# A change to a kernel

A Trainium2 kernel in Tile for eight cores. Each change is traced through the code before it is run; then its result is given, and at the end why.

## The inputs

From the reference program:

~~~python
D_MODEL = 2048
BATCH = 1
SEQ = 256
DEPTH = 1
CHUNK = 64
PLE_DIM = 256
EPS = 1e-6
GLA_HEADS = 4
GLA_DK = D_MODEL // (2 * GLA_HEADS)
GLA_DV = D_MODEL // GLA_HEADS
GLA_LOWRANK = 16
GLA_TAU = 16.0
DN_HEADS = 16
DN_DK = D_MODEL // DN_HEADS
DN_DV = D_MODEL // DN_HEADS
DN_CONV = 4
D_FF = 4 * D_MODEL
GLA_QK = GLA_HEADS * GLA_DK
GLA_V = GLA_HEADS * GLA_DV
DN_QK = DN_HEADS * DN_DK
DN_V = DN_HEADS * DN_DV
DN_QKV = 2 * DN_QK + DN_V
IN_SPLITS = (GLA_QK, GLA_QK, GLA_V, GLA_V, GLA_LOWRANK, DN_QKV, DN_V, DN_HEADS, DN_HEADS, D_MODEL, D_MODEL)
D_IN = 2 * GLA_QK + 2 * GLA_V + GLA_LOWRANK + DN_QKV + DN_V + 2 * DN_HEADS + 2 * D_MODEL
kernel_name = "hybrid_gla_gated_deltanet_block"
_first_inputs = setup_float32
~~~

The reference program's inputs, by name, type and shape, before any split over the cores:

~~~text
x: bfloat16 [1, 256, 2048]
p: bfloat16 [1, 1, 256, 256]
g_mix: bfloat16 [1, 2048]
w_in: bfloat16 [1, 2048, 18480]
gla_w2: bfloat16 [1, 16, 1024]
gla_b: bfloat16 [1, 1024]
gla_norm: bfloat16 [1, 512]
dn_conv: bfloat16 [1, 4, 6144]
dn_a_log: bfloat16 [1, 16]
dn_dt_bias: bfloat16 [1, 16]
dn_norm: bfloat16 [1, 128]
w_out: bfloat16 [1, 2048, 2048]
g_mlp: bfloat16 [1, 2048]
w_up: bfloat16 [1, 2048, 8192]
w_down: bfloat16 [1, 8192, 2048]
g_ple: bfloat16 [1, 2048]
w_ple_gate: bfloat16 [1, 2048, 2048]
w_ple_proj: bfloat16 [1, 256, 2048]
g_final: bfloat16 [2048]
~~~

## The kernel

This version passes the check below. Parts that the changes do not touch are left out, as marked.

~~~python
import numpy as np
import concourse.bass as bass
from concourse import mybir
A = mybir.AluOpType
AF = mybir.ActivationFunctionType
F32 = mybir.dt.float32
F16 = mybir.dt.float16
BF = mybir.dt.bfloat16
AX = ("core_a", "core_b", "hbm")
PAIR = ("core_a", "core_b")
# ... lines 11 to 23 stand in the diff
        "g_ple": (None, AX),
        "g_final": (AX,),
        "dn_a_log": (None, AX),
        "dn_dt_bias": (None, AX),
        "gla_w2": (None, None, PAIR),
# ... lines 29 to 37 left out
        ((i // 32 == j // 32) & (i // 16 != j // 16)).astype(np.float32),
        ((i // 64 == j // 64) & (i // 32 != j // 32)).astype(np.float32),
        (i // 64 != j // 64).astype(np.float32),
    ]
    return np.concatenate(parts, axis=1).astype(np.float16)
# ... lines 43 to 49 stand in the diff
    V, S, G, T = nc.vector, nc.scalar, nc.gpsimd, nc.tensor
    def kt(shape, dt, name):
        return keep.tile(shape, dt, name=name)
    def wt(shape, dt, tag, bufs=None):
        return work.tile(shape, dt, name=tag, tag=tag, bufs=bufs)
    def wslot(shape):
        return wts.tile(shape, BF, name="w", tag="w")
    def big(shape, dt):
        return wts.tile(shape, dt, name="w", tag="w")
    def m2(shape, dt):
        return keep.tile(shape, dt, name="m2", tag="m2", bufs=6)
    def pa(shape=(128, 2, 256), dt=F32):
        return pacc.tile(list(shape), dt, name="acc", tag="acc")
    def ps(shape, dt=F32):
        return psm.tile(list(shape), dt, name="sm", tag="sm")
    S.preload_act_table_set("natural_log_exp_and_others")
    gall = [kt([8, 128], F32, f"gall{b}") for b in range(2)]
# ... lines 67 to 87 stand in the diff
    V.memset(hT[:, 0, 0:1], 0.0)
    for b in range(2):
        nc.sync.dma_start(out=xs[:, b, :], in_=x[b * 128:(b + 1) * 128, :])
    grow = kt([16, 128], BF, "grow")
    S.dma_start(out=grow[:], in_=ins["g_mix"][0].rearrange("(k p) -> k p", p=128))
    glabr = kt([2, 128], BF, "glabr")
    S.dma_start(out=glabr[:], in_=ins["gla_b"][0].rearrange("(k p) -> k p", p=128))
    w2 = kt([16, 256], BF, "w2")
    S.dma_start(out=w2[:], in_=ins["gla_w2"][0])
    dtb = kt([128, 2], BF, "dtb")
    S.dma_start(out=dtb[:], in_=ins["dn_dt_bias"][0:1, :].to_broadcast([128, 2]))
# ... lines 99 to 101 left out
    G.memset(id32[:], 0.0)
    G.affine_select(out=id32[:], in_=id32[:], compare_op=A.not_equal, fill=1.0, base=0, pattern=[[-1, 128]], channel_multiplier=1)
    id16 = kt([128, 128], F16, "id16")
    V.tensor_copy(id16[:], id32[:])
    idb = kt([128, 128], BF, "idb")
    V.tensor_copy(idb[:], id32[:])
    w_in = ins["w_in"][0]
# ... lines 109 to 116 stand in the diff
    def small(shape, name, src, dt=BF, dst=None):
        t = kt(shape, dt, name)
        nc.sync.dma_start(out=t[:], in_=src)
        return t
    crow = kt([12, 256], BF, "crow")
    for part in range(3):
        nc.sync.dma_start(out=crow[part * 4:part * 4 + 4, :], in_=ins["dn_conv"][0][:, bass.ds(pid * 256 + part * 2048, 256)])
    load_w("dk", C_DQ + 2048)
    wsm = kt([128, 16, 48], BF, "wsm")
# ... lines 126 to 136 stand in the diff
    vrow = kt([7, 128], BF, "vrow")
    nc.sync.dma_start(out=vrow[4:6, :],
                      in_=ins["gla_norm"][0:1, bass.ds((pid % 2) * 256, 256)].rearrange("a (k p) -> (a k) p", p=128))
# ... lines 140 to 166 stand in the diff
    V.memset(ones32[:], 1.0)
    epsc = kt([128, 4], F32, "epsc")
    V.memset(epsc[:, 0:1], EPS)
    V.memset(epsc[:, 1:2], 1.0)
    V.memset(epsc[:, 2:3], -0.5 * float(np.log(128.0)))
# ... lines 172 to 174 left out
    pgm = ps([128, 16], BF)
    T.transpose(pgm[:], grow[:], idb[0:16, 0:16])
    gmix = kt([128, 16], F32, "gmix")
    V.tensor_copy(gmix[:], pgm[:])
    junk = [wt([128, 1024], BF, "ke") for i in range(2)]
# ... lines 180 to 182 left out
    for b in range(2):
        S.activation(junk[0][:], xs[:, b, 0:1024], AF.Square, scale=2048.0 ** -0.5, accum_out=ss0[:, b, 0:1])
# ... lines 185 to 188 left out
        for q in range(4):
# ... lines 190 to 193 left out
            hs = slice(b * 128, b * 128 + 128)
# ... lines 195 to 211 left out
    pgb_ = ps([128, 2], BF)
    T.transpose(pgb_[:], glabr[:], idb[0:2, 0:2])
    glab = kt([128, 2], F32, "glab")
    V.tensor_copy(glab[:], pgb_[:])
    P = _Plan({"acc": 4, "mis": 4, "zc": 2, "cv": 2, "f4": 6, "hw": 4, "mm": 3})
    def acc_t(shape):
        return P.tile("acc", lambda: pacc.tile(list(shape), F32, name="acc", tag="acc"))
    def mis_t(shape, dt=F32):
        return P.tile("mis", lambda: psm.tile(list(shape), dt, name="sm", tag="sm"))
    def wk_t(pool, shape, dt=F32):
        n = {"zc": 2, "cv": 2, "f4": 6, "hw": 4}[pool]
        return P.tile(pool, lambda: work.tile(list(shape), dt, name=pool, tag=pool, bufs=n))
    def mm(n, cnt=1, fp32=False):
        return cnt * max(n / 1950.0 * (4 if fp32 else 1), 0.02)
    def ac(n, ps_=False, ap=False):
# ... lines 227 to 233 stand in the diff
        for t in range(2):
            acc = acc_t([128, 256])
            res.append(acc)
            for k0 in range(0, 16, 2):
                def fn(t=t, acc=acc, k0=k0):
                    for k in range(k0, k0 + 2):
                        if rows:
# ... lines 241 to 247 stand in the diff
    for b in range(2):
        def fn(b=b):
            for k in range(16):
                T.matmul(psml()[:, b, :], hT[:, k, b * 128:(b + 1) * 128], wsm[:, k, :], start=(k == 0), stop=(k == 15))
        P.op("T", 0.35, fn, r=["hT"], w=[psml], at=AT_["sm"], boost=30)
    sm = kt([128, 2, 20], F32, "smp")
    def fn():
        V.tensor_copy(sm[:, :, 0:16], psml()[:, :, 0:16])
        V.tensor_copy(sm[:, :, 16:18], psml()[:, :, bass.ds(vpid * 2 + 16, 2)])
        V.tensor_copy(sm[:, :, 18:20], psml()[:, :, bass.ds(vpid * 2 + 32, 2)])
    P.op("V", 0.3, fn, r=[psml], w=["sm"])
# ... lines 259 to 263 left out
    P.op("V", 0.07, lambda: V.tensor_tensor(av[:], sm[:, :, 16:18], dtb[:].unsqueeze(1).to_broadcast([128, 2, 2]), A.add), r=["sm"], w=["av"])
    P.op("V", 0.07, lambda: V.tensor_scalar(be[:], sm[:, :, 18:20], -LIM, None, A.max), r=["sm"], w=["be"])
# ... lines 266 to 269 left out
    P.op("V", 0.07, lambda: V.scalar_tensor_tensor(sp[:], av[:], 0.0, sp[:], A.max, A.add), r=["av"], w=["sp"])
    P.op("V", 0.07, lambda: V.scalar_tensor_tensor(gt[:], sp[:], -1.0, ea[:].unsqueeze(1).to_broadcast([128, 2, 2]), A.mult, A.mult), r=["sp", "ea"], w=["gt"])
# ... lines 272 to 275 left out
    def fn():
        T.matmul(pgc()[:, 0, :], U32[:, 0:128], gt[:, 0, :], start=True, stop=True)
        T.matmul(pgc()[:, 1, :], U32[:, 128:256], gt[:, 0, :], start=True, stop=False)
        T.matmul(pgc()[:, 1, :], U32[:, 0:128], gt[:, 1, :], start=False, stop=True)
    P.op("T", 0.3, fn, r=["gt"], w=[pgc], at=15.5)
    gcol = kt([128, 2, 2], F32, "gcol")
    P.op("V", 0.07, lambda: V.tensor_copy(gcol[:], pgc()[:]), r=[pgc], w=["gcol"])
    E16 = [[kt([128, 256 - 128 * b], F16, f"E{hd}{b}") for b in range(2)] for hd in range(2)]
    for hd in range(2):
        pgb = mis_t([128, 256])
        def fn(hd=hd, pgb=pgb):
            T.matmul(pgb()[:, 0:128], gt[:, 0, hd:hd + 1].to_broadcast([128, 128]), U32[:, 0:128], start=True, stop=True)
            T.matmul(pgb()[:, 128:256], gt[:, 0, hd:hd + 1].to_broadcast([128, 128]), U32[:, 128:256], start=True, stop=False)
            T.matmul(pgb()[:, 128:256], gt[:, 1, hd:hd + 1].to_broadcast([128, 128]), U32[:, 0:128], start=False, stop=True)
# ... lines 290 to 293 left out
            P.op("V", dv(W, ap=True), lambda d=d, W=W, pgb=pgb, b=b, hd=hd: V.tensor_scalar(d()[:, 0:W], pgb()[:, 128 * b:256], gcol[:, b, hd:hd + 1], 0.0, A.subtract, A.min), r=[pgb, "gcol"], w=[d])
            P.op("S", ac(W), lambda d=d, W=W: S.activation(d()[:, 0:W], d()[:, 0:W], AF.Exp), w=[d])
            P.op("G", 0.15 + W * 0.0019, lambda d=d, W=W, b=b, hd=hd: G.tensor_tensor(E16[hd][b][:], d()[:, 0:W], INCL[:, 0:W], A.mult), r=[d], w=[f"E{hd}{b}"], at=15.5)
    lrT = kt([16, 256], F16, "lrT")
    plr = mis_t([16, 256])
    def fn():
        for b in range(2):
            T.transpose(plr()[:, b * 128:(b + 1) * 128], sm[:, b, 0:16], id32[:])
    P.op("T", 0.35, fn, r=["sm"], w=[plr])
    P.op("V", 0.33, lambda: V.tensor_copy(lrT[:], plr()[:]), r=[plr], w=["lrT"])
# ... lines 304 to 313 left out
        P.op("V", dv(256, ap=True), lambda pf=pf, mn=mn, t=t: V.tensor_scalar(mn()[:], pf()[:], glab[:, t:t + 1], 0.0, A.add, A.min), r=[pf], w=[mn])
        P.op("S", ac(256), lambda lg=lg: S.activation(lg()[:], lg()[:], AF.Exp, scale=-1.0), w=[lg])
        P.op("S", ac(256, ap=True), lambda lg=lg: S.activation(lg()[:], lg()[:], AF.Ln, bias=one_ap), w=[lg, "ln"])
        P.op("V", 0.58, lambda lg=lg, mn=mn, t=t: V.tensor_tensor_scan(cum[:, t, :], mn()[:], lg()[:], 0.0, A.add, A.subtract), r=[lg, mn], w=[("cum", t)])
        def fn(t=t):
            V.tensor_scalar(refn[:, t, :, 0], mid[:, t, :, 31], -1.0 / 16, None, A.mult)
            V.tensor_scalar(refn[:, t, :, 1], mid[:, t, :, 31], 1.0 / 16, None, A.mult)
        P.op("V", 0.2, fn, r=[("cum", t)], w=[("refn", t)])
        def fn(t=t):
            for n in range(4):
                S.activation(qe[t]()[:, n * 64:(n + 1) * 64], cum[:, t, n * 64:(n + 1) * 64], AF.Exp, bias=refn[:, t, n, 0:1], scale=1.0 / 16)
# ... lines 325 to 329 left out
            def fn(t=t):
                V.memset(zc[t]()[:, 0:3], 0.0)
# ... lines 332 to 335 left out
                P.op("V", dv(256, ap=True), lambda t=t, tap=tap: V.scalar_tensor_tensor(c[t]()[:], zc[t]()[:, tap:tap + 256], cw[:, t, part * 4 + tap:part * 4 + tap + 1], c[t]()[:], A.mult, A.add), r=[zc[t]], w=[c[t]])
# ... lines 337 to 344 left out
    for hd in range(2):
        e = wk_t("f4", [128, 256])
        c = ck[hd]
        P.op("V", dv(256, True), lambda e=e, c=c: V.tensor_scalar(e()[:], c()[:], -LIM, None, A.max), r=[c], w=[e])
# ... lines 349 to 351 left out
        P.op("V", dv(256), lambda e=e, c=c, hd=hd: V.tensor_tensor(kf[:, hd, :], c()[:], e()[:], A.mult), r=[e, c], w=[("kf", hd)])
# ... lines 353 to 355 left out
        def fn(pks=pks, ksq=ksq):
            for b in range(2):
                T.matmul(pks()[:, b:b + 1], ksq()[:, b * 128:(b + 1) * 128], onesb[:, 0:1], start=True, stop=True)
# ... lines 359 to 361 left out
        P.op("V", 0.07, lambda hd=hd: V.tensor_tensor(wk[:, :, hd], rk[:, :, hd], be[:, :, hd], A.mult), r=[("rk", hd), "be"], w=[("wk", hd)])
        P.op("V", 0.07, lambda hd=hd: V.tensor_scalar(nrk[:, :, hd], rk[:, :, hd], -1.0, None, A.mult), r=[("rk", hd)], w=[("nrk", hd)])
        pbw = mis_t([128, 256])
        def fn(pbw=pbw, hd=hd):
            for b in range(2):
                T.matmul(pbw()[:, b * 128:(b + 1) * 128], wk[:, b, hd:hd + 1].to_broadcast([128, 128]), id16[:], start=True, stop=True)
        P.op("T", mm(128, 2), fn, r=[("wk", hd)], w=[pbw])
        P.op("V", dv(256), lambda pbw=pbw, hd=hd: V.tensor_tensor(kb[:, hd, :], kf[:, hd, :], pbw()[:], A.mult), r=[pbw, ("kf", hd)], w=[("kb", hd)])
# ... lines 370 to 373 left out
            P.op("V", dv(W, ap=True), lambda pk=pk, b=b, hd=hd, W=W: V.scalar_tensor_tensor(NT[b][:, hd, :], pk()[:, 0:W], nrk[:, b, hd:hd + 1], E16[hd][b][:], A.mult, A.mult), r=[pk, ("nrk", hd), f"E{hd}{b}"], w=[(f"NT{b}", hd)])
# ... lines 375 to 381 left out
        def fn():
            for hd in range(2):
                T.matmul(p()[:, hd, 0, :], l0(hd), r0_(hd), start=True, stop=True)
                T.matmul(p()[:, hd, 1, :], l1(hd), r1_(hd), start=True, stop=True)
# ... lines 386 to 393 left out
        P.op("V", dv(256, True), lambda Pm=Pm, b=b: V.tensor_tensor(Pm()[:, :, 1, :], NT[b][:, :, 0:128], BD16.unsqueeze(1).to_broadcast([128, 2, 128]), A.mult), r=[f"NT{b}"], w=[(Pm, 1)])
        pt = mis_t([128, 2, 128], F16)
        def fn(pt=pt, Pm=Pm):
            for hd in range(2):
                T.transpose(pt()[:, hd, :], Pm()[:, hd, 1, :], id16[:])
# ... lines 399 to 401 left out
            P.op("G", 0.62, lambda b=b, l=l: G.tensor_tensor(OFFT[b][l][:], NT[b][:, :, 0:128], OFFM[l].unsqueeze(1).to_broadcast([128, 2, 128]), A.mult), r=[f"NT{b}"], w=[f"off{b}{l}"])
        P.op("V", dv(512, True), lambda Pm=Pm, X=X: V.tensor_tensor(X()[:], Pm()[:], I4, A.add), r=[Pm], w=[X])
# ... lines 404 to 415 left out
                P.op("V", dv(512), lambda X2=X2, X=X, px=px: V.tensor_tensor(X2()[:], px()[:], X()[:], A.add), r=[px, X], w=[X2])
                st[b][1] = X2
    for l in range(3):
        for b in range(2):
            X = st[b][1]
            py = mis_t([128, 2, 128])
            def fn(py=py, X=X, b=b, l=l):
                for hd in range(2):
                    T.matmul(py()[:, hd, :], OFFT[b][l][:, hd, :], X()[:, hd, 0, :], start=True, stop=True)
# ... lines 425 to 430 left out
                P.op("V", dv(512), lambda X2=X2, X=X, px=px: V.tensor_tensor(X2()[:], px()[:], X()[:], A.add), r=[px, X], w=[X2])
# ... lines 432 to 434 left out
                def fn(px=px, Y=Y, X=X):
                    for hd in range(2):
                        T.matmul(px()[:, hd, :], Y()[:, hd, :], X()[:, hd, 1, :], start=True, stop=True)
                P.op("T", mm(128, 2), fn, r=[X, Y], w=[px])
                XI = kt([128, 2, 128], F16, f"XI{b}")
                P.op("V", dv(256), lambda XI=XI, px=px, X=X: V.tensor_tensor(XI[:], px()[:], X()[:, :, 1, :], A.add), r=[px, X], w=[f"XI{b}"])
# ... lines 441 to 444 left out
        P.op("V", dv(256), lambda: V.scalar_tensor_tensor(out[:, t, :], e()[:], 1.0, c()[:], A.add, A.mult), r=[e, c], w=[(key, t)])
# ... lines 446 to 450 left out
    for hd in range(2):
# ... lines 452 to 457 left out
            P.op("V", dv(W, ap=True), lambda pq=pq, b=b, hd=hd, W=W: V.scalar_tensor_tensor(PT[b][:, hd, :], pq()[:, 0:W], rk[:, b, hd:hd + 1], E16[hd][b][:], A.mult, A.mult), r=[pq, ("rk", hd), f"E{hd}{b}"], w=[(f"PT{b}", hd)])
# ... lines 459 to 462 left out
    for hd in range(2):
        silu2(cv_[hd], vf, "vf", hd)
        pvr = mis_t([128, 2, 128], F16)
        def fn(hd=hd, pvr=pvr):
            for b in range(2):
                T.transpose(pvr()[:, b, :], vf[:, hd, b * 128:(b + 1) * 128], id16[:])
# ... lines 469 to 474 left out
    P.op("V", 0.07, lambda: V.tensor_copy(vcol[:], pv()[:]), r=[pv], w=["vcol"])
    gmlp, gple, glan, dnn = vcol[:, 0:2], vcol[:, 2:4], vcol[:, 4:6], vcol[:, 6:7]
    gmx = kt([128, 2], F32, "gmx")
    nn = kt([128, 3], F32, "nn")
    P.op("V", 0.75, lambda: V.tensor_reduce(gmx[:, 0:1], nrm[:], axis=mybir.AxisListType.X, op=A.max, apply_absolute_value=True), w=["gmx"], at=37.0)
    def fn():
        V.tensor_scalar(gmx[:, 0:1], gmx[:, 0:1], 1e-30, None, A.max)
        V.reciprocal(gmx[:, 1:2], gmx[:, 0:1])
        V.tensor_scalar(nn[:, 0:2], glan, gmx[:, 1:2], 0.25, A.mult, A.mult)
        V.tensor_scalar(nn[:, 2:3], dnn, gmx[:, 1:2], 0.25, A.mult, A.mult)
# ... lines 485 to 495 left out
        P.op("V", dv(256), lambda t=t: V.scalar_tensor_tensor(qin[:, t, :], qkl[t][:, bass.ds(vq, 1), :].rearrange("p o f -> p (o f)"), 1.0 / 16, qe[t]()[:], A.mult, A.mult), r=["qkl", qe[t]], w=[("qin", t)])
        P.op("V", 0.2, lambda t=t: V.tensor_copy(gks[:, t, :], qkl[t][:, bass.ds(vq + 1, 1), :].rearrange("p o f -> p (o f)")), r=["qkl"], w=[("gks", t)])
# ... lines 498 to 503 left out
            P.op("V", dv(W), lambda ke=ke, n=n, t=t, W=W: V.tensor_tensor(kin[n][:, t, :], ke()[:, 0:W], gks[:, t, 0:W], A.mult), r=[ke, ("gks", t)], w=[(f"kin{n}", t)])
    agv = proj("gv", rows=True)
    gv = kt([128, 2, 256], F16, "gv")
# ... lines 507 to 514 left out
            def fn(psc=psc, n=n, b=b, r=r):
                for t in range(2):
                    T.matmul(psc()[0:r, :], kin[n][:, t, b * 128:b * 128 + r], qin[:, t, n * 64:(n + 1) * 64], start=(t == 0), stop=(t == 1))
# ... lines 518 to 521 left out
                P.op("V", 0.14, lambda psc=psc, n=n, b=b, r=r: V.tensor_tensor(AT[0:r, b, n * 64:(n + 1) * 64], psc()[0:r, :], U32[0:r, (n % 2) * 64:(n % 2) * 64 + 64], A.mult), r=[psc], w=[("AT", n)])
# ... lines 523 to 526 left out
    for h in range(2):
        hs = slice(h * 128, h * 128 + 128)
        pog = mis_t([128, 2, 128])
        def fn(pog=pog, h=h, hs=hs):
            for t in range(2):
                for b in range(h + 1):
                    T.matmul(pog()[:, t, :], gv[:, b, t * 128:(t + 1) * 128], AT[:, b, hs], start=(b == 0), stop=(b == h))
        P.op("T", mm(128, 2 * (h + 1)), fn, r=["gv"] + [("AT", n) for n in range(2 * h, 2 * h + 2)], w=[pog])
        gsq = wk_t("hw", [128, 2, 128], BF)
        P.op("S", ac(256, True), lambda gsq=gsq, pog=pog: S.activation(gsq()[:], pog()[:], AF.Square), r=[pog], w=[gsq])
        P.op("V", dv(256), lambda pog=pog, hs=hs: V.tensor_copy(og[:, :, hs], pog()[:]), r=[pog], w=[("og", h)])
        pgs = mis_t([1, 128])
        def fn(pgs=pgs, gsq=gsq):
            for t in range(2):
                T.matmul(pgs()[:], onesb[:, 0:1], gsq()[:, t, :], start=(t == 0), stop=(t == 1))
# ... lines 542 to 548 stand in the diff
        P.op("V", 0.07, lambda rg=rg, pgn=pgn: V.tensor_scalar(rg[:], pgn()[:], 1.0 / 512, EPS, A.mult, A.add), r=[pgn], w=[f"rg{h}"])
        P.op("G", 0.5, lambda rg=rg: G.tensor_tensor(rg[:], rg[:], epsc[:, 3:4], A.pow), w=[f"rg{h}"])
        prg = mis_t([128, 128])
        P.op("T", 0.27, lambda rg=rg, prg=prg: T.matmul(prg()[:], rg[:].to_broadcast([128, 128]), id32[:], start=True, stop=True), r=[f"rg{h}"], w=[prg])
        for t in range(2):
            P.op("V", 0.26, lambda t=t, hs=hs, prg=prg: V.scalar_tensor_tensor(og[:, t, hs], og[:, t, hs], nn[:, t:t + 1], prg()[:], A.mult, A.mult), r=[prg, "nn"], w=[("og", h)])
    vn = [kt([128, 2, 128], F16, f"vn{b}") for b in range(2)]
    rhs2 = kt([128, 2, 128], F16, "rhs2")
    def pair(out, l, r_, rd):
        def fn():
            for hd in range(2):
                T.matmul(out()[:, hd, :], l(hd), r_(hd), start=True, stop=True)
        P.op("T", mm(128, 2), fn, r=rd, w=[out])
    p1, p2, p3 = (mis_t([128, 2, 128]) for _ in range(3))
    pair(p1, lambda hd: XT[0][:, hd, :], lambda hd: vr[:, hd, 0, :], ["XI0", "vr"])
    P.op("V", dv(256), lambda: V.tensor_copy(vn[0][:], p1()[:]), r=[p1], w=["vn0"])
    pair(p2, lambda hd: NT[0][:, hd, 128:256], lambda hd: vn[0][:, hd, :], ["NT0", "vn0"])
    P.op("V", dv(256), lambda: V.tensor_tensor(rhs2[:], p2()[:], vr[:, :, 1, :], A.add), r=[p2, "vr"], w=["rhs2"])
    pair(p3, lambda hd: XT[1][:, hd, :], lambda hd: rhs2[:, hd, :], ["XI1", "rhs2"])
    P.op("V", dv(256), lambda: V.tensor_copy(vn[1][:], p3()[:]), r=[p3], w=["vn1"])
    for h in range(2):
        hs = slice(h * 128, h * 128 + 128)
        pod = mis_t([128, 2, 128])
        def fn(pod=pod, h=h, hs=hs):
            for hd in range(2):
                T.matmul(pod()[:, hd, :], vn[0][:, hd, :], PT[0][:, hd, hs], start=True, stop=(h == 0))
                if h:
                    T.matmul(pod()[:, hd, :], vn[1][:, hd, :], PT[1][:, hd, :], start=False, stop=True)
# ... lines 577 to 581 left out
        def fn(pn=pn, osq=osq, hs=hs):
            for hd in range(2):
                T.matmul(pn()[:, hd:hd + 1], osq()[:, hd, :], onesb[:, 0:1], start=True, stop=False)
                T.matmul(pn()[:, hd:hd + 1], qsq[:, hd, hs], onesb[:, 0:1], start=False, stop=True)
        P.op("T", 0.08, fn, r=[osq, "qsq"], w=[pn])
        rd = kt([128, 2], F32, f"rd{h}")
        P.op("V", 0.07, lambda rd=rd, pn=pn: V.tensor_scalar(rd[:], pn()[:], 128.0 * EPS * EPS, None, A.add), r=[pn], w=[f"rd{h}"])
        P.op("G", 0.67, lambda rd=rd: G.tensor_tensor(rd[:], rd[:], epsc[:, 3:4].to_broadcast([128, 2]), A.pow), w=[f"rd{h}"])
        prd = mis_t([128, 2, 128])
        def fn(prd=prd, rd=rd):
            for hd in range(2):
                T.matmul(prd()[:, hd, :], rd[:, hd:hd + 1].to_broadcast([128, 128]), id32[:], start=True, stop=True)
        P.op("T", 0.53, fn, r=[f"rd{h}"], w=[prd])
        P.op("V", dv(256, ap=True), lambda prd=prd, hs=hs: V.scalar_tensor_tensor(od[:, :, hs], od[:, :, hs], nn[:, 2:3], prd()[:], A.mult, A.mult), r=[prd, "nn"], w=[("od", h)])
    mx = [kt([128, 2, 128], F16, f"mx{h}") for h in range(2)]
    for h in range(2):
        hs = slice(h * 128, h * 128 + 128)
        terms = []
        for sname, gname, o, ok in (("z", "gb", od, "od"), ("gg", "ga", og, "og")):
            accs = []
            for name in (sname, gname):
                acc = acc_t([128, 2, 128])
                accs.append(acc)
                w = wtile[name]
                for t in range(2):
                    for k0 in range(0, 16, 4):
# ... lines 608 to 614 stand in the diff
            P.op("V", dv(256), lambda e2=e2, p=accs[0], m_=m_: V.scalar_tensor_tensor(m_()[:], e2()[:], 1.0, p()[:], A.add, A.mult), r=[e2, accs[0]], w=[m_])
            P.op("V", dv(256), lambda m_=m_, o=o, hs=hs: V.tensor_tensor(m_()[:], m_()[:], o[:, :, hs], A.mult), r=[(ok, h)], w=[m_])
            P.op("S", ac(256, True), lambda e1=e1, p=accs[1]: S.activation(e1()[:], p()[:], AF.Tanh, scale=0.5), r=[accs[1], "ln"], w=[e1])
            P.op("V", dv(256), lambda e1=e1, m_=m_: V.scalar_tensor_tensor(m_()[:], e1()[:], 1.0, m_()[:], A.add, A.mult), r=[e1], w=[m_])
            terms.append(m_)
        P.op("V", dv(256), lambda a=terms[0], b=terms[1], h=h: V.tensor_tensor(mx[h][:], a()[:], b()[:], A.add), r=terms, w=[f"mx{h}"])
        P.op("G", 0.1, lambda h=h: send((mall[h], mx[h][:].rearrange("p t s -> p (t s)"), "R p f -> S p R f", "repeat"))(), r=[f"mx{h}"], w=[f"mall{h}", "send"], boost=5 - 5 * h, after=2.5)
    xoT = kt([128, 2, 256], BF, "xoT")
    xog = m2([128, 2, 256], F32)
    V.memset(xog[:, 0, 0:1], 0.0)
    gg2 = kt([128, 2], F32, "gg2")
    P.op("V", 0.07, lambda: V.tensor_scalar(gg2[:], gmlp, gmx[:, 0:1], None, A.mult), r=["vcol", "nn"], w=["gg2"])
    for t in range(2):
        px = mis_t([128, 256], BF)
        def fn(t=t, px=px):
            for b in range(2):
                T.transpose(px()[:, b * 128:(b + 1) * 128], xo[:, b, t * 128:(t + 1) * 128], idb[:])
        P.op("T", mm(128, 2), fn, w=[px], at=44.0)
# ... lines 633 to 635 left out
    for t in range(2):
        px = mis_t([128, 256], BF)
        def fn(t=t, px=px):
            for b in range(2):
                T.transpose(px()[:, b * 128:(b + 1) * 128], pp[:, b, t * 128:(t + 1) * 128], idb[:])
        P.op("T", mm(128, 2), fn, w=[px], at=48.0)
        P.op("S", ac(256, True), lambda t=t, px=px: S.copy(ppT[:, t, :], px()[:]), r=[px], w=[("ppT", t)])
# ... lines 643 to 646 left out
    for b in range(2):
        px = mis_t([128, 256])
        def fn(b=b, px=px):
            for k in range(2):
                T.matmul(px()[:], ppT[:, k, b * 128:(b + 1) * 128], wpj[:, k, :], start=(k == 0), stop=(k == 1))
        P.op("T", mm(256, 2), fn, r=["ppT"], w=[px], at=52.0)
        P.op("S", ac(256, True), lambda b=b, px=px: S.activation(prj[:, b, :], px()[:], AF.Copy, scale=0.5), r=[px], w=[("prj", b)])
        P.op("G", 0.75, lambda b=b: G.tensor_tensor(prg_[:, b, :], prj[:, b, :], gfb[:], A.mult), r=[("prj", b)], w=[("prg", b)], at=75.0)
    x2 = m2([128, 2, 256], F32)
    x2g = m2([128, 2, 256], F32)
    x3 = m2([128, 2, 256], F32)
# ... lines 658 to 670 stand in the diff
        pss = mis_t([1, 128])
        def fn():
            for t in range(2):
                T.matmul(pss()[:], onesb[:, 0:1], sq()[:, t, :], start=(t == 0), stop=(t == 1))
# ... lines 675 to 681 stand in the diff
        for t in range(2):
            for k0 in range(0, 16, 4):
                def fn(t=t, k0=k0, pw=pw, h=h):
# ... lines 685 to 702 stand in the diff
        P.op("T", 0.05, lambda h=h, prc=prc: T.matmul(prc()[:], s2[h][:], ones32[:, 0:1], start=True, stop=True), r=[f"s2{h}"], w=[prc])
        P.op("V", 0.07, lambda r2c=r2c, prc=prc: V.tensor_scalar(r2c[:], prc()[:], 1.0 / 2048, EPS, A.mult, A.add), r=[prc], w=[f"r2c{h}"])
        P.op("G", 0.5, lambda r2c=r2c: G.tensor_tensor(r2c[:], r2c[:], epsc[:, 3:4], A.pow), w=[f"r2c{h}"])
        pr2 = mis_t([128, 128])
        P.op("T", 0.27, lambda r2c=r2c, pr2=pr2: T.matmul(pr2()[:], r2c[:].to_broadcast([128, 128]), id32[:], start=True, stop=True), r=[f"r2c{h}"], w=[pr2])
        P.op("V", 0.2, lambda h=h, pr2=pr2: V.tensor_copy(r2[h][:], pr2()[:]), r=[pr2], w=[f"r2{h}"])
        for m in range(4):
            pu = acc_t([128, 2, 128])
            for t in range(2):
                for k0 in range(0, 16, 4):
# ... lines 713 to 749 stand in the diff
            for t in range(2):
                T.transpose(px()[:, t * 128:(t + 1) * 128], x3[:, t, hs], id32[:])
        P.op("T", 0.37, fn, r=[("x3", h)], w=[px])
        P.op("V", dv(256), lambda h=h, px=px: V.tensor_tensor(x3r[h][:], px()[:], prj[:, h, :], A.add), r=[px, ("prj", h)], w=[f"x3r{h}"])
        P.op("V", dv(256), lambda h=h: V.tensor_tensor(x3g[h][:], x3r[h][:], gfb[:], A.mult), r=[f"x3r{h}"], w=[f"x3g{h}"])
        pr3 = mis_t([128, 1])
        r3 = kt([128, 1], F32, f"r3{h}")
        P.op("T", 0.05, lambda h=h, pr3=pr3: T.matmul(pr3()[:], s3[h][:], ones32[:, 0:1], start=True, stop=True), r=[f"s3{h}"], w=[pr3])
        P.op("V", 0.07, lambda r3=r3, pr3=pr3: V.tensor_scalar(r3[:], pr3()[:], 4.0 / 2048, 4.0 * EPS, A.mult, A.add), r=[pr3], w=[f"r3{h}"])
        P.op("G", 0.5, lambda r3=r3: G.tensor_tensor(r3[:], r3[:], epsc[:, 3:4], A.pow), w=[f"r3{h}"])
        pgt = acc_t([128, 256])
# ... lines 761 to 768 stand in the diff
            dum = kt([128, 1], F32, "dum")
            P.op("S", 1.4, lambda: S.activation(dum[:], epsc[:, 1:2], AF.Ln), r=[e], w=["dum"], boost=-2)
        fin = kt([128, 256], BF, f"fin{h}")
        fss = kt([128, 1], F32, f"fss{h}")
# ... lines 773 to 783 stand in the diff
            P.op("S", 0.19, lambda r4=r4: S.activation(r4[:], r4[:], AF.Ln, bias=eps_ap, scale=1.0 / 2048), r=["dum"], w=[f"r4{h}"])
            P.op("S", 0.1, lambda r4=r4: S.activation(r4[:], r4[:], AF.Exp, scale=-0.5), w=[f"r4{h}"])
        else:
            P.op("V", 0.07, lambda r4=r4: V.tensor_scalar(r4[:], r4[:], 1.0 / 2048, EPS, A.mult, A.add), w=[f"r4{h}"])
# ... lines 788 to 799 stand in the diff
class _Tile:
    def __init__(self, pool, make):
        self.pool, self.make, self.obj, self.left, self.live = pool, make, None, 0, False
    def __call__(self):
        if self.obj is None:
            self.obj = self.make()
# ... lines 806 to 808 left out
class _Plan:
    def __init__(self, caps):
        self.caps, self.ops, self.seen, self.known = dict(caps), [], {}, {"hT", "wd0"}
    def tile(self, pool, make):
        return _Tile(pool, make)
    def op(self, eng, dur, fn, r=(), w=(), at=0.0, boost=0.0, after=0.0):
        o = _Op()
        o.eng, o.dur, o.fn, o.at, o.boost, o.after = eng, dur, fn, at, boost, after
        o.preds, o.succs, o.tiles = set(), set(), set()
        for keys, wr in ((r, False), (w, True)):
            for k in keys:
                base, sub = k if isinstance(k, tuple) else (k, None)
                if isinstance(base, _Tile):
                    o.tiles.add(base)
                if not wr and not isinstance(base, _Tile) and base not in self.seen and base not in self.known:
                    raise KeyError(base)
                hist = self.seen.setdefault(base, [])
                for p, psub, pw in hist:
                    if p is not o and (wr or pw) and (sub is None or psub is None or sub == psub):
                        o.preds.add(p)
                hist.append((o, sub, wr))
        for t in o.tiles:
            t.left += 1
        for p in o.preds:
            p.succs.add(o)
        o.idx = len(self.ops)
        self.ops.append(o)
        return o
    def lat(self, p, o):
        return p.after + ((0.0 if p.eng == "T" else 0.08) if p.eng == o.eng else 0.14)
    def run(self, start):
# ... lines 840 to 844 left out
        for o in self.ops:
            o.wait, o.rt = len(o.preds), o.at
# ... lines 847 to 849 left out
        while left:
            best = None
            for e, cand in todo.items():
                for o in cand:
# ... lines 854 to 862 left out
                    key = (round(max(rt, t[e]), 3), -o.prio, o.idx)
                    if best is None or key < best[0]:
                        best = (key, o, rt)
            _, o, rt = best
# ... lines 867 to 893 left out
~~~

## The check

Each version is built for the chip and then run in the instruction-level simulator with its race detector on. The run must end, and the outputs must be finite and agree with the reference within bounds. A version can fail by a data race, a semaphore race, a deadlock, NaN or inf, wrong values, a read of memory that it has not written, or a refusal by the build. The simulator fills memory that was never written with NaN and refuses most reads of bytes that still belong to an earlier tile. Tile gives a tile its slot at its first write; tiles of one tag take their slots in the order in which the code first writes them, while other ready work may be reordered; a deadlock over slots is found when the kernel is built.

## Change 1, to the kernel above

~~~diff
--- before.py
+++ after.py
@@ -11,13 +11,15 @@
 GROUPS = [list(range(8))]
 EPS = 1e-6
 LIM = 40.0
+BOOST = {"g": 30}
+NEARLY = 1
 C_GQ, C_GK, C_GV, C_GG, C_LR = 0, 1024, 2048, 4096, 6144
 C_DQ, C_DZ, C_DA, C_DB, C_GA, C_GB = 6160, 12304, 14352, 14368, 14384, 16432
 def input_shard_spec():
     return {
         "w_out": (None, None, AX),
         "w_up": (None, None, AX),
-        "w_down": (None, AX, None),
+        "w_down": (None, None, AX),
         "w_ple_gate": (None, None, AX),
         "w_ple_proj": (None, None, AX),
         "g_mlp": (None, AX),
@@ -43,7 +45,7 @@
 def kernel(tc, ins, outs):
     nc = tc.nc
     with tc.sbuf_pool(name="keep", bufs=1) as keep, tc.sbuf_pool(name="work", bufs=2) as work, \
-            tc.sbuf_pool(name="wts", bufs=10) as wts, \
+            tc.sbuf_pool(name="wts", bufs=7) as wts, \
             tc.psum_pool(name="pacc", bufs=4) as pacc, tc.psum_pool(name="psm", bufs=4) as psm:
         _body(tc, nc, ins, outs, keep, work, wts, pacc, psm)
 def _body(tc, nc, ins, outs, keep, work, wts, pacc, psm):
@@ -67,21 +69,22 @@
     landa = [kt([128, 8, 256], BF, f"landa{b}") for b in range(2)]
     landb = [kt([128, 8, 256], BF, f"landb{b}") for b in range(2)]
     mall = [t[:].bitcast(F16) for t in landa]
-    yr = fall = landa
+    fall = landa
+    ul = [kt([128, 16, 256], BF, f"ul{m}") for m in range(4)]
     a2 = a3 = landb
     s2 = [kt([8, 128], F32, f"s2{b}") for b in range(2)]
     s3 = [kt([8, 128], F32, f"s3{b}") for b in range(2)]
     fsa = [kt([128, 8, 1], F32, f"fsa{b}") for b in range(2)]
-    outs_all = [t[:] for l in (gall, landa, landb, s2, s3, fsa) for t in l]
-    ctx = tc.collective(replica_groups=GROUPS, shared_outs=outs_all, sems=19)
+    outs_all = [t[:] for l in (gall, landa, landb, s2, s3, fsa, ul) for t in l]
+    ctx = tc.collective(replica_groups=GROUPS, shared_outs=outs_all, sems=26)
     cc = ctx.__enter__()
     sem_i = iter(cc.sems)
     def send(*items, **kw):
         sem = next(sem_i)
         tot = 0
         for dst, src, pat, kind in items:
-            tot += cc.remote_dma_broadcast_einops(dst[:], src, remote_sem=sem, **{kind: pat})
-        return lambda: cc.wait_inc(sem, tot, acquire=[i[0][:] for i in items])
+            tot += cc.remote_dma_broadcast_einops(dst, src, remote_sem=sem, **{kind: pat})
+        return lambda: cc.wait_inc(sem, tot, acquire=[i[0] for i in items])
     x = ins["x"][0]
     xs = big([128, 2, 2048], BF)
     hT = big([128, 16, 256], F16)
@@ -109,8 +112,8 @@
     wtile = {}
     def wrows(ap):
         return ap.rearrange("(k p) c -> p k c", p=128)
-    def load_w(name, base, hd=False):
-        t = wslot([128, 16, 256])
+    def load_w(name, base, hd=False, t=None):
+        t = wslot([128, 16, 256]) if t is None else t
         off = (pid // 2) * 256 + (pid % 2) * 1024 + base if hd else pid * 256 + base
         nc.sync.dma_start(out=t[:], in_=wrows(w_in[:, bass.ds(off, 256)]))
         wtile[name] = t
@@ -126,11 +129,11 @@
     nc.sync.dma_start(out=wsm[:, :, 0:16], in_=wrows(w_in[:, C_LR:C_LR + 16]))
     nc.sync.dma_start(out=wsm[:, :, 16:48], in_=wrows(w_in[:, C_DA:C_DA + 32]))
     alog = small([128, 2], "alog", ins["dn_a_log"][0:1, :].to_broadcast([128, 2]))
-    load_w("dq", C_DQ)
+    load_w("g", C_GQ, True)
     ctab = nc.inline_tensor(_const_table())
     c16 = small([128, 768], "c16", ctab[:, :], F16)
+    load_w("dq", C_DQ)
     load_w("dv", C_DQ + 4096)
-    load_w("g", C_GQ, True)
     seltab = nc.inline_tensor(np.array([[1.0 if r // 2 == c // 2 else 0.0 for r in range(8)] for c in range(8)], np.float32), name="seltab")
     selc = small([8, 1], "selc", seltab[bass.ds(pid, 1), :].rearrange("a b -> b a"), F32)
     load_w("gv", C_GV)
@@ -140,27 +143,28 @@
     nc.sync.dma_start(out=vrow[6:7, :], in_=ins["dn_norm"][0:1, :])
     nc.sync.dma_start(out=vrow[0:2, :], in_=ins["g_mlp"][0].rearrange("(k p) -> k p", p=128))
     nc.sync.dma_start(out=vrow[2:4, :], in_=ins["g_ple"][0].rearrange("(k p) -> k p", p=128))
-    load_w("z", C_DZ)
+    load_w("z", C_DZ, t=ul[0])
     nrm = kt([128, 640], BF, "nrm")
     nc.sync.dma_start(out=nrm[:, 0:512], in_=ins["gla_norm"][0:1, :].to_broadcast([128, 512]))
     nc.sync.dma_start(out=nrm[:, 512:640], in_=ins["dn_norm"][0:1, :].to_broadcast([128, 128]))
-    load_w("gb", C_GB)
+    load_w("gb", C_GB, t=ul[1])
     xo = small([128, 2, 256], "xo", x[:, bass.ds(pid * 256, 256)].rearrange("(b p) c -> p b c", p=128))
-    load_w("gg", C_GG)
+    load_w("gg", C_GG, t=ul[2])
     pp = small([128, 2, 256], "pp", ins["p"][0, 0].rearrange("(b p) c -> p b c", p=128))
     wpj = small([128, 2, 256], "wpj", wrows(ins["w_ple_proj"][0]))
-    load_w("ga", C_GA)
+    load_w("ga", C_GA, t=ul[3])
     gfb = small([128, 256], "gfb", ins["g_final"][:].rearrange("(a c) -> a c", a=1).to_broadcast([128, 256]))
     wo = wslot([128, 16, 256])
     nc.sync.dma_start(out=wo[:], in_=wrows(ins["w_out"][0]))
     wu = [wslot([128, 16, 256]) for _ in range(4)]
     for q in range(4):
         nc.sync.dma_start(out=wu[q][:], in_=wrows(ins["w_up"][0][:, q * 256:(q + 1) * 256]))
-    wd = [wslot([128, 8, 512]) for _ in range(4)]
-    wg = wslot([128, 16, 256])
-    late = [(wd[q][:], wrows(ins["w_down"][0][:, q * 512:(q + 1) * 512])) for q in range(4)]
-    late.append((wg[:], wrows(ins["w_ple_gate"][0])))
-    nc.sync.dma_start(out=late[0][0], in_=late[0][1])
+    wdr = ins["w_down"][0].rearrange("(r m j p) c -> m j p r c", r=8, m=4, j=2, p=128)
+    wd = [None] * 4
+    for q in range(NEARLY):
+        wd[q] = wslot([128, 8, 2, 256])
+        for j in range(2):
+            nc.sync.dma_start(out=wd[q][:, :, j, :], in_=wdr[q, j])
     onesb = kt([128, 128], BF, "onesb")
     V.memset(onesb[:], 1.0)
     ones32 = kt([8, 128], F32, "ones32")
@@ -227,7 +231,7 @@
         return (0.05 if ps_ else 0.10) + n * 0.00083 + (0.1 if ap else 0)
     def dv(n, fast=False, ap=False):
         return 0.07 + n * (0.00052 if fast else 0.00104) + (0.06 if ap else 0)
-    AT_ = {"dk": 8.3, "sm": 10.0, "dq": 13.7, "dv": 18.5, "g": 21.7, "gv": 25.0, "z": 28.5, "gb": 32.0, "gg": 35.5, "ga": 39.0}
+    AT_ = {"dk": 9.0, "sm": 10.8, "g": 14.0, "dq": 17.8, "dv": 21.0, "gv": 24.2, "z": 27.4, "gb": 31.2, "gg": 34.8, "ga": 38.8}
     def proj(name, hs=None, rows=False):
         w = wtile[name]
         res = []
@@ -241,7 +245,7 @@
                             T.matmul(acc()[:], hT[:, k, t * 128:(t + 1) * 128], w[:, k, :], start=(k == 0), stop=(k == 15))
                         else:
                             T.matmul(acc()[:], w[:, k, t * 128:(t + 1) * 128], hT[:, k, :], start=(k == 0), stop=(k == 15))
-                P.op("T", mm(256, 2), fn, r=["hT"], w=[acc], at=AT_[name])
+                P.op("T", mm(256, 2), fn, r=["hT"], w=[acc, "pj" + name], at=AT_[name], boost=BOOST.get(name, 0) if k0 == 14 else 0)
         return res
     adk = proj("dk")
     psml = mis_t([128, 2, 48])
@@ -542,7 +546,7 @@
         P.op("T", mm(128, 2), fn, r=[gsq], w=[pgs])
         gss = kt([1, 128], F32, f"gss{h}")
         P.op("V", 0.2, lambda gss=gss, pgs=pgs: V.tensor_copy(gss[:], pgs()[:]), r=[pgs], w=[f"gss{h}"])
-        P.op("G", 0.1, lambda gss=gss, h=h: send((gall[h], gss[:], "R p f -> S (R p) f", "repeat"))(), r=[f"gss{h}"], w=[f"gall{h}", "send"], after=2.2)
+        P.op("G", 0.1, lambda gss=gss, h=h: send((gall[h][:], gss[:], "R p f -> S (R p) f", "repeat"))(), r=[f"gss{h}"], w=[f"gall{h}", "send"], after=2.2)
         pgn = mis_t([128, 1])
         rg = kt([128, 1], F32, f"rg{h}")
         P.op("T", 0.05, lambda h=h, pgn=pgn: T.matmul(pgn()[:], gall[h][:], selc[:], start=True, stop=True), r=[f"gall{h}"], w=[pgn])
@@ -608,7 +612,7 @@
                         def fn(acc=acc, w=w, t=t, k0=k0, hs=hs):
                             for k in range(k0, k0 + 4):
                                 T.matmul(acc()[:, t, :], w[:, k, t * 128:(t + 1) * 128], hT[:, k, hs], start=(k == 0), stop=(k == 15))
-                        P.op("T", mm(128, 4), fn, r=["hT"], w=[acc], at=AT_[name], boost=0)
+                        P.op("T", mm(128, 4), fn, r=["hT"], w=[acc, "gseq"], at=AT_[name])
             e2, e1 = wk_t("f4", [128, 2, 128]), wk_t("f4", [128, 2, 128])
             m_ = P.tile("mm", lambda: work.tile([128, 2, 128], F32, name="mm", tag="mm", bufs=3))
             P.op("S", ac(256, True), lambda e2=e2, p=accs[0]: S.activation(e2()[:], p()[:], AF.Tanh, scale=0.5), r=[accs[0], "ln"], w=[e2])
@@ -658,13 +662,13 @@
     x4 = [kt([128, 256], F32, f"x4{b}") for b in range(2)]
     r2 = [kt([128, 128], F32, f"r2{h}") for h in range(2)]
     paid = {}
-    def gather_rows(src, cols, add, akey, hs, dst, dsum, nm, h, dkey):
+    def gather_rows(src, tiles, cols, add, akey, hs, dst, nm, h, dkey):
         pay = kt([128, 2, 128], BF, f"pay{nm}{h}")
         for t in range(2):
             def fn(t=t):
-                paid[nm, h] = V.scalar_tensor_tensor(pay[:, t, :], src()[:, t, :], cols[:, t:t + 1], add[:, t, hs], A.mult, A.add)
-            P.op("V", dv(128, ap=True), fn, r=[src, akey], w=[(f"pay{nm}{h}", t)], boost=3)
-        P.op("G", 0.1, lambda: send((dst, pay[:].rearrange("p t s -> p (t s)"), "R p f -> S p R f", "repeat"))(), r=[f"pay{nm}{h}"], w=[dkey, "send"], after=2.3)
+                paid[nm, h] = V.scalar_tensor_tensor(pay[:, t, :], src[t](), cols[:, t:t + 1], add[:, t, hs], A.mult, A.add)
+            P.op("V", dv(128, ap=True), fn, r=[tiles[t], akey], w=[(f"pay{nm}{h}", t)], boost=3)
+        P.op("G", 0.1, lambda: send((dst[:], pay[:].rearrange("p t s -> p (t s)"), "R p f -> S p R f", "repeat"))(), r=[f"pay{nm}{h}"], w=[dkey, "send"], after=2.3)
     def sum_rows(xt, xkey, hs, dsum, nm, h, dkey):
         sq = wk_t("hw", [128, 2, 128], BF)
         P.op("S", ac(256), lambda: S.activation(sq()[:], xt[:, :, hs], AF.Square), r=[xkey], w=[sq])
@@ -675,7 +679,7 @@
         P.op("T", mm(128, 2), fn, r=[sq], w=[pss])
         ssr = kt([1, 128], F32, f"ssr{nm}{h}")
         P.op("V", 0.2, lambda: V.tensor_copy(ssr[:], pss()[:]), r=[pss], w=[f"ssr{nm}{h}"])
-        P.op("G", 0.1, lambda: send((dsum, ssr[:], "R p f -> S (R p) f", "repeat"))(), r=[f"ssr{nm}{h}"], w=[dkey, "send"], after=2.0)
+        P.op("G", 0.1, lambda: send((dsum[:], ssr[:], "R p f -> S (R p) f", "repeat"))(), r=[f"ssr{nm}{h}"], w=[dkey, "send"], after=2.0)
     for h in range(2):
         hs = slice(h * 128, h * 128 + 128)
         pw = acc_t([128, 2, 128])
@@ -685,18 +689,30 @@
                     for k in range(k0, k0 + 4):
                         T.matmul(pw()[:, t, :], wo[:, k, t * 128:(t + 1) * 128], mall[h][:, k // 2, (k % 2) * 128:(k % 2) * 128 + 128], start=(k == 0), stop=(k == 15))
                 P.op("T", mm(128, 4), fn, r=[f"mall{h}"], w=[pw])
-        gather_rows(pw, gg2, xog, "xog", hs, a2[h], s2[h], "b", h, f"a2{h}")
+        gather_rows([lambda t=t, pw=pw: pw()[:, t, :] for t in range(2)], [pw, pw], gg2, xog, "xog", hs, a2[h], "b", h, f"a2{h}")
         P.op("V", dv(256, ap=True), lambda hs=hs, pw=pw: V.scalar_tensor_tensor(x2[:, :, hs], pw()[:], gmx[:, 0:1], xoT[:, :, hs], A.mult, A.add), r=[pw, "xoT", "gg2", "kin2", "kin3"], w=[("x2", h)])
         sum_rows(x2, ("x2", h), hs, s2[h], "b", h, f"s2{h}")
         for t in range(2):
             P.op("V", 0.2, lambda t=t, hs=hs: V.tensor_scalar(x2g[:, t, hs], x2[:, t, hs], gple[:, t:t + 1], None, A.mult), r=[("x2", h), "mx1"], w=[("x2g", h)], boost=-20)
-    for i, (dst, src) in enumerate(late[1:]):
-        def fn(dst=dst, src=src):
-            d_ = nc.sync.dma_start(out=dst, in_=src)
-            tc.add_manual_dep(d_.ins, paid["b", 1].ins.name, mybir.DependencyInfo(mybir.DependencyClass.Sync, mybir.DependencyReason.DATA), reason="exchange first")
-        P.op("P", 0.5, fn, r=["payb1"], w=["SP", f"wd{i + 1}"], after=5.0 + 3.2 * i)
+    wgl = []
+    def late_load(make, src, key, i):
+        def fn():
+            t = make()
+            for o_, i_ in ([(t[:], src)] if key == "wg" else [(t[:, :, j, :], src[j]) for j in range(2)]):
+                d_ = nc.sync.dma_start(out=o_, in_=i_)
+                tc.add_manual_dep(d_.ins, paid["b", 1].ins.name, mybir.DependencyInfo(mybir.DependencyClass.Sync, mybir.DependencyReason.DATA), reason="exchange first")
+        P.op("P", 0.5, fn, r=["payb1"], w=["SP", key], after=5.0 + 3.2 * i)
+    def mk(q):
+        def make():
+            wd[q] = wslot([128, 8, 2, 256])
+            return wd[q]
+        return make
+    for q in range(NEARLY, 4):
+        late_load(mk(q), wdr[q], f"wd{q}", q - NEARLY)
+    def mkg():
+        wgl.append(wslot([128, 16, 256]))
+        return wgl[0]
     u = [wt([128, 8, 128], BF, "u") for h in range(2)]
-    yp_ = big([128, 2, 8, 256], BF)
     for h in range(2):
         prc = mis_t([128, 1])
         r2c = kt([128, 1], F32, f"r2c{h}")
@@ -713,37 +729,35 @@
                     def fn(t=t, k0=k0, pu=pu, h=h, m=m):
                         for k in range(k0, k0 + 4):
                             T.matmul(pu()[:, t, :], wu[m][:, k, t * 128:(t + 1) * 128], a2[h][:, k // 2, (k % 2) * 128:(k % 2) * 128 + 128], start=(k == 0), stop=(k == 15))
-                    P.op("T", mm(128, 4), fn, r=[f"a2{h}"], w=[pu])
+                    P.op("T", mm(128, 4), fn, r=[f"a2{h}"], w=[pu, "useq"])
             tr = P.tile("mm", lambda: work.tile([128, 2, 128], F32, name="mm", tag="mm", bufs=3))
             P.op("V", dv(256), lambda tr=tr, pu=pu, h=h: V.scalar_tensor_tensor(tr()[:], pu()[:], 0.0, r2[h][:].unsqueeze(1).to_broadcast([128, 2, 128]), A.max, A.mult), r=[pu, f"r2{h}"], w=[tr])
             P.op("S", ac(256), lambda tr=tr, h=h, m=m: S.activation(u[h][:, m * 2:m * 2 + 2, :], tr()[:], AF.Square), r=[tr], w=[(f"u{h}", m)])
-    for h in range(2):
-        for d in range(8):
-            py = acc_t([128, 2, 128])
-            for t in range(2):
-                for k0 in range(0, 8, 4):
-                    def fn(t=t, k0=k0, py=py, h=h, d=d):
-                        c = (d % 2) * 256 + t * 128
-                        for k in range(k0, k0 + 4):
-                            T.matmul(py()[:, t, :], wd[d // 2][:, k, c:c + 128], u[h][:, k, :], start=(k == 0), stop=(k == 7))
-                    P.op("T", mm(128, 4), fn, r=[f"u{h}", f"wd{d // 2}"], w=[py])
-            def fn(py=py, h=h, d=d):
-                dst = yp_[:, h, d, :].rearrange("p (t s) -> p t s", t=2)
-                V.tensor_copy(dst, py()[:]) if d % 2 else S.copy(dst, py()[:])
-            P.op("V" if d % 2 else "S", dv(256) if d % 2 else ac(256, True), fn, r=[py], w=[(f"yp{h}", d)])
-        P.op("G", 0.1, lambda h=h: send((yr[h], yp_[:, h, :, :], "R p S f -> S p R f", "rearrange"))(), r=[f"yp{h}"], w=[f"yr{h}", "send"], after=2.2)
+            P.op("G", 0.1, lambda h=h, m=m: send((ul[m][:, h * 8:h * 8 + 8, :], u[h][:, m * 2:m * 2 + 2, :].rearrange("p j s -> p (j s)"), "R p f -> S p R f", "repeat"))(), r=[(f"u{h}", m)], w=[f"ul{h}{m}", "send"], after=2.6)
+    late_load(mkg, wrows(ins["w_ple_gate"][0]), "wg", 4 - NEARLY)
     x3r = [kt([128, 256], F32, f"x3r{b}") for b in range(2)]
     x3g = [kt([128, 256], F32, f"x3g{b}") for b in range(2)]
-    ot_ = big([128, 2, 2048], BF)
+    otl = []
+    def ot_(h, c0, c1):
+        if not otl:
+            otl.append(big([128, 2, 2048], BF))
+        return otl[0][:, h, c0 * 256:c1 * 256]
     for h in range(2):
         hs = slice(h * 128, h * 128 + 128)
-        py = mis_t([128, 2, 128])
-        def fn(h=h, py=py):
-            for r in range(8):
-                T.matmul(py()[:].rearrange("p t s -> p (t s)"), idb[:], yr[h][:, r, :], start=(r == 0), stop=(r == 7))
-        P.op("T", mm(256, 8), fn, r=[f"yr{h}"], w=[py], boost=5)
-        gather_rows(py, gple, x2g, ("x2g", h), hs, a3[h], s3[h], "c", h, f"a3{h}")
-        P.op("V", dv(256), lambda hs=hs, py=py: V.tensor_tensor(x3[:, :, hs], py()[:], x2[:, :, hs], A.add), r=[py, ("x2", h)], w=[("x3", h)])
+        py = []
+        for t in range(2):
+            p_ = acc_t([128, 128])
+            py.append(p_)
+            for m in range(4):
+                for r0_ in range(0, 8, 2):
+                    def fn(h=h, t=t, m=m, r0_=r0_, p_=p_):
+                        for r in range(r0_, r0_ + 2):
+                            for j in range(2):
+                                T.matmul(p_()[:], wd[m][:, r, j, t * 128:t * 128 + 128], ul[m][:, h * 8 + r, j * 128:j * 128 + 128], start=(m + r + j == 0), stop=(m + r + j == 11))
+                    P.op("T", mm(128, 4), fn, r=[f"ul{h}{m}", f"wd{m}"], w=[p_, "dseq"])
+        gather_rows([lambda t=t, py=py: py[t]()[:] for t in range(2)], py, gple, x2g, ("x2g", h), hs, a3[h], "c", h, f"a3{h}")
+        for t in range(2):
+            P.op("V", dv(128), lambda hs=hs, p_=py[t], t=t: V.tensor_tensor(x3[:, t, hs], p_()[:], x2[:, t, hs], A.add), r=[py[t], ("x2", h)], w=[("x3", h)])
         sum_rows(x3, ("x3", h), hs, s3[h], "c", h, f"s3{h}")
         px = mis_t([128, 256])
         def fn(hs=hs, px=px):
@@ -761,8 +775,8 @@
         for k0 in range(0, 16, 2):
             def fn(h=h, pgt=pgt, k0=k0):
                 for k in range(k0, k0 + 2):
-                    T.matmul(pgt()[:], a3[h][:, k // 2, (k % 2) * 128:(k % 2) * 128 + 128], wg[:, k, :], start=(k == 0), stop=(k == 15))
-            P.op("T", mm(256, 2), fn, r=[f"a3{h}", "wd4"], w=[pgt])
+                    T.matmul(pgt()[:], a3[h][:, k // 2, (k % 2) * 128:(k % 2) * 128 + 128], wgl[0][:, k, :], start=(k == 0), stop=(k == 15))
+            P.op("T", mm(256, 2), fn, r=[f"a3{h}", "wg"], w=[pgt])
         e = wk_t("f4", [128, 256])
         P.op("S", 0.36, lambda e=e, pgt=pgt, r3=r3: S.activation(e()[:], pgt()[:], AF.Tanh, scale=r3[:]), r=[pgt, f"r3{h}"], w=[e])
         if h:
@@ -773,11 +787,11 @@
         f1, f2 = wk_t("f4", [128, 256]), wk_t("f4", [128, 256])
         P.op("V", dv(256), lambda e=e, f1=f1, h=h: V.tensor_tensor(f1()[:], e()[:], prg_[:, h, :], A.mult), r=[e, ("prg", h)], w=[f1], boost=3)
         P.op("V", dv(256), lambda fin=fin, f1=f1, h=h: V.tensor_tensor(fin[:], f1()[:], x3g[h][:], A.add), r=[f1, f"x3g{h}"], w=[f"fin{h}"], boost=3)
-        P.op("G", 0.1, lambda fin=fin, h=h: send((fall[h], fin[:], "R p f -> S p R f", "repeat"))(), r=[f"fin{h}"], w=[f"fall{h}", "send"], after=2.3)
+        P.op("G", 0.1, lambda fin=fin, h=h: send((fall[h][:], fin[:], "R p f -> S p R f", "repeat"))(), r=[f"fin{h}"], w=[f"fall{h}", "send"], after=2.3)
         P.op("V", dv(256), lambda e=e, f2=f2, h=h: V.tensor_tensor(f2()[:], e()[:], prj[:, h, :], A.mult), r=[e, ("prj", h)], w=[f2])
         P.op("V", dv(256), lambda f2=f2, h=h: V.tensor_tensor(x4[h][:], f2()[:], x3r[h][:], A.add), r=[f2, f"x3r{h}"], w=[f"x4{h}"])
         P.op("V", 0.4, lambda f2=f2, h=h, fss=fss: V.scalar_tensor_tensor(f2()[:], x4[h][:], 1.0, x4[h][:], A.mult, A.mult, accum_out=fss[:]), r=[f"x4{h}"], w=[f2, f"fss{h}"])
-        P.op("G", 0.1, lambda fss=fss, h=h: send((fsa[h], fss[:], "R p f -> S p R f", "repeat"))(), r=[f"fss{h}"], w=[f"fsa{h}", "send"], after=2.0)
+        P.op("G", 0.1, lambda fss=fss, h=h: send((fsa[h][:], fss[:], "R p f -> S p R f", "repeat"))(), r=[f"fss{h}"], w=[f"fsa{h}", "send"], after=2.0)
         r4 = kt([128, 1], F32, f"r4{h}")
         P.op("V", 0.08, lambda r4=r4, h=h: V.tensor_reduce(r4[:], fsa[h][:].rearrange("p r o -> p (r o)"), axis=mybir.AxisListType.X, op=A.add), r=[f"fsa{h}"], w=[f"r4{h}"])
         if h:
@@ -788,12 +802,12 @@
             P.op("G", 0.5, lambda r4=r4: G.tensor_tensor(r4[:], r4[:], epsc[:, 3:4], A.pow), w=[f"r4{h}"])
         for q, (c0, c1) in enumerate(((0, 6), (6, 8))):
             src = fall[h][:, c0:c1, :].rearrange("p r c -> p (r c)")
-            dst = ot_[:, h, c0 * 256:c1 * 256]
+            dst = lambda h=h, c0=c0, c1=c1: ot_(h, c0, c1)
             if q == 0:
-                P.op("V", 0.5, lambda dst=dst, src=src, r4=r4: V.tensor_scalar(dst, src, r4[:], None, A.mult), r=[f"r4{h}", f"fall{h}"], w=[("ot", (h, q))])
+                P.op("V", 0.5, lambda dst=dst, src=src, r4=r4: V.tensor_scalar(dst(), src, r4[:], None, A.mult), r=[f"r4{h}", f"fall{h}"], w=[("ot", (h, q))])
             else:
-                P.op("S", 0.6, lambda dst=dst, src=src, r4=r4: S.activation(dst, src, AF.Copy, scale=r4[:]), r=[f"r4{h}", f"fall{h}"], w=[("ot", (h, q))])
-            P.op("P", 0.6, lambda dst=dst, h=h, c0=c0, c1=c1: nc.sync.dma_start(out=outs[0][0, h * 128:(h + 1) * 128, c0 * 256:c1 * 256], in_=dst), r=[("ot", (h, q))], w=["SP"])
+                P.op("S", 0.6, lambda dst=dst, src=src, r4=r4: S.activation(dst(), src, AF.Copy, scale=r4[:]), r=[f"r4{h}", f"fall{h}"], w=[("ot", (h, q))])
+            P.op("P", 0.6, lambda dst=dst, h=h, c0=c0, c1=c1: nc.sync.dma_start(out=outs[0][0, h * 128:(h + 1) * 128, c0 * 256:c1 * 256], in_=dst()), r=[("ot", (h, q))], w=["SP"])
     with tc.manual_schedule(engines={T.engine, S.engine, V.engine, G.engine, nc.sync.engine}):
         P.run({"T": 10.9, "S": 12.0, "V": 11.8, "G": 8.0, "P": 20.0})
     ctx.__exit__(None, None, None)
~~~

### Trace

1. Hunks in order.
 - `BOOST`, `NEARLY` are added; `w_down` is sharded by its last axis.
 - Pool `wts` goes from 10 to 7 slots of 8 KiB.
 - `yr` goes. Four kept tiles `ul` [128, 16, 256] BF join `outs_all`; sems go from 19 to 26; `send` takes an AP as it stands.
 - `load_w` takes a target. `g` loads earlier; z, gb, gg, ga go into `ul[0..3]`.
 - `wd` becomes [128, 8, 2, 256], one tile loaded early, the rest by `late_load`, as is `wg`.
 - `AT_`, boosts and order keys `pj…`, `gseq`, `useq`, `dseq` change the plan.
 - `gather_rows` takes per-t sources.
 - `yp_` and its partial-sum exchange go. Eight `ul` sends and a full-depth down projection come in.
 - `ot_` becomes lazy.

2. Sharding and indices. Each core now holds w_down as 8192 rows by 256 columns. `"(r m j p) c -> m j p r c"` factors 8·4·2·128 = 8192, so `wdr[q, j]` is [128, 8, 256], equal to `wd[q][:, :, j, :]`. Core r produces `u[h][:, m*2 + j, :]` from its up columns m·256 + j·128 + p, global row r·1024 + m·256 + j·128 + p: the same factorisation. The send flattens (j s) to 256 and lands in `ul[m][:, h*8 + r, :]`; the matmul reads `ul[m][:, h * 8 + r, j * 128:...]` with `wd[m][:, r, j, ...]`. The first trip (0,0,0), a middle one (2,3,1) and the last (3,7,1) pair the same rows.

3. Accumulation flags. Is `m + r + j == 0` met once, and `== 11` once? The sum is zero only at (0,0,0). Its maximum 3 + 7 + 1 = 11 is met only at (3,7,1). Each op carries four matmuls, and all write `p_` and `dseq`, so the plan keeps emission order. One [128, 128] F32 output is 512 bytes per partition, within one bank. There are two separate accumulators per h, so neither group clears the other's bits.

4. Remote writes over live weights. `ul[0..3]` hold z, gb, gg, ga until both halves' gate matmuls have read them. Can another core's `u[0]` land while this core still runs its h = 1 gate matmuls? A sender needs `a2[0]`, hence this core's `payb0`. Through data alone, `payb0` depends on `pw` for h = 0, which does not need the h = 1 gates, and the plan might place that `pw` first. That path alone leaves the hazard open.

5. The send chain must then be tested. Every send op carries `w=[..., "send"]`. In `op`, two writers of one key with no sub-key give a predecessor edge in emission order. The mall loop emits both `send((mall[h], mx[h]...))` ops before any `payb` send, so G issues mall0, mall1, payb0. The mall1 send reads `mx[1]`, made by V from all four h = 1 gate accumulators. GpSimd therefore cannot send `payb0` before those gates have finished. A remote `u[0]` needs that payload, so the overwrite is ordered for all four tiles. The `acquire` AP covers the local readers of the landed half.

6. The other landing buffers lost the yr step. `fall[0]` overwrites `landa[0]`, last read as `mall[0]` by `pw`. A sender reaches `fall` after `a3[0]`, which needs this core's payc0 send. That send is chained behind payb1, itself after this core's `pw` for h = 1. `a3[h]` overwrites `a2[h]`: its sender needs all `ul{h}{m}`, including this core's m = 3, made after its last read of `a2[h]`. Both close.

7. Semaphores. Printed sends are gall 2, mall 2, a2 2, s2 2, ul 8, a3 2, s3 2, fall 2, fsa 2 = 24 against 26. Before, the printed sends were 18 against 19, so one unseen send would make 25. Each send takes its own semaphore, so no wait is met by another's increments. All cores follow one send order.

8. Slots of tag w. Code order is xs and hT, then dk, g, dq, dv, gv: seven. wo needs xs's slot, free after hT is formed. wu0..3 and wd0 need slots from dk, g, dq, dv, gv or hT, whose readers wait on no weight behind them in the sync queue. The small loads and the four `ul` loads are issued ahead of wo. Late on, wd1 and wd2 can take hT's and wo's slots, wd3 and wg those of wu0 and wu1, and `ot_` that of wu2.

9. Does a T order exist where a down matmul waiting on wd3 stands ahead of the h = 1 up matmul that frees wu0? The late `wd` loads chain on "SP" with `after` 5.0, 8.2, 11.4, and `lat` adds `p.after` to every successor. In the plan wd3 is ready about 26 µs after payb1. The h = 1 up matmuls become ready a few µs after payb1, and the T choice takes the earliest start. They therefore come well before; no cycle is found. `dseq` leaves only one unfinished down accumulator of the four acc slots at a time.

10. Names and late binding. `wd[m]` is read inside `fn`, after the op with key `wd{m}`; `wd0` is in `known`. `wgl[0]` follows "wg". `paid["b", 1]` is set by payb1's V op, a predecessor of every late load. Both `gather_rows` calls pass ten arguments. `late_load` binds its arguments per call; the send lambda binds h and m. `ot_` makes its tile at the first V or S write, and the output DMA reads it behind ("ot", (h, q)).

11. Operands. V reads one PSUM source plus SBUF in `pay` and `x3`. G touches no PSUM: `u`, `pay` and `fin` are SBUF. Every element of `ul[m]` half h is written by the eight cores before its wait returns.

12. Space. `ul` adds 32 KiB and the pool gives back 24 KiB, a net 8 KiB per partition; the whole total cannot be formed since kept tiles stand in omitted lines. Unprinted send calls, if any, are also unseen.

13. Weighing. No printed line yields a fault. The riskiest new access is the remote write of `u[0]` into tiles still holding gate weights. The "send" chain closes it by putting the mall1 send before payb0. The remaining doubt is the unseen space total. The forecast is that it should pass.

Verdict before the run: it passes the check (chance of passing: 77 in 100).

### Result

The version passed the check.

## Why change 1 passed

A near version read memory that it had not written, or went out of bounds:

~~~text
concourse.bass_interp.WorkerFailure: Worker process crashed during simulation: 1 (exit code 1), 2 (exit code 1), 3 (exit code 1), 4 (exit code 1), 6 (exit code 1), 7 (exit code 1), 8 (exit code 1)
Worker 1 raised RuntimeError: Attempt to read data for psum tensor acc_1988 (id: 125) accessed memory that's potentially conflicting with
- acc_1885 (line 222, id: 122)
~~~

From that version to this one:

~~~diff
--- before.py
+++ after.py
@@ -756,5 +756,5 @@
                                 T.matmul(p_()[:], wd[m][:, r, j, t * 128:t * 128 + 128], ul[m][:, h * 8 + r, j * 128:j * 128 + 128], start=(m + r + j == 0), stop=(m + r + j == 11))
                     P.op("T", mm(128, 4), fn, r=[f"ul{h}{m}", f"wd{m}"], w=[p_, "dseq"])
-        gather_rows([lambda t=t: py[t]()[:] for t in range(2)], py, gple, x2g, ("x2g", h), hs, a3[h], "c", h, f"a3{h}")
+        gather_rows([lambda t=t, py=py: py[t]()[:] for t in range(2)], py, gple, x2g, ("x2g", h), hs, a3[h], "c", h, f"a3{h}")
         for t in range(2):
             P.op("V", dv(128), lambda hs=hs, p_=py[t], t=t: V.tensor_tensor(x3[:, t, hs], p_()[:], x2[:, t, hs], A.add), r=[py[t], ("x2", h)], w=[("x3", h)])
~~~

The place where it could most easily have broken is the late-bound accumulator list in the down loop. `P.op` only stores `fn`; the bodies run in `P.run`, after both trips over `h`. By then the name `py` of `_body` holds the list of h = 1. The `c` call protects itself with `[lambda t=t, py=py: py[t]()[:] for t in range(2)]`, so the h = 0 payload reads its own two accumulators, which the `tiles` argument also gives to the plan.

The near version differs only by lacking `py=py` there. Its h = 0 `pay` op was planned behind the h = 0 tiles, but its body called the h = 1 `_Tile`. `__call__` makes the tile if none exists, so the read likely came before any h = 1 matmul had written it. The message fits: reading `acc_1988` touched memory that still conflicts with `acc_1885`; both names are of the `acc` pool, which has four slots. The message does not print which ops owned those two tiles.

The deciding rule is in the code (a closure reads its name when called) together with the message. The other large risk, remote `u` landing in `ul` tiles that hold gate weights, is closed by the `"send"` key: the mall1 send precedes payb0.

On a chip. No chip run of this version is shown, and a pass in the simulator leaves that open.

The trace in hindsight. The forecast was right. Step 5 decided it, by ordering payb0 behind the h = 1 gates. 24 printed sends, 8192 = 8·4·2·128, seven early slots, a net 8 KiB and about 26 µs recount correctly.

The trace is thin where the near version failed. Step 10 tests late binding in `late_load` and the send lambda but never the `py=py` of the `gather_rows` call.

Step 7's "one unseen send" is a guess. Step 8 on xs's release and step 9 on the plan rest partly on left-out lines. The pass settles the doubts over space and slots for the build, and shows no semaphore shortage.

To carry over. When a change hands deferred plan ops a callable built in a loop, check that every name rebound by the next trip is bound as a default or as an argument of a call, and that the tiles the body calls are those declared to the plan.
